# A change to a kernel

A Trainium2 kernel in raw Bass for eight cores. Each change is traced through the code before it is run; then its result is given, and at the end why.

## The inputs

From the reference program:

~~~python
D_MODEL = 1024
BATCH = 1
SEQ = 16384
DEPTH = 1
DEC_BATCH = 8
DEC_SEQ = 32
PAST_LEN = 4096
CHUNK = 64
MIX_WIDTH = D_MODEL
CONV_WIDTH = MIX_WIDTH // 2
CONV_HEADS = 8
CONV_K = 3
CONV_HIST = CONV_K - 1
POOL_WIDTH = MIX_WIDTH - CONV_WIDTH
POOL_WINDOWS = (2, 4, 8, 16)
POOL_GROUPS = len(POOL_WINDOWS)
POOL_GROUP = POOL_WIDTH // POOL_GROUPS
POOL_HIST = max(POOL_WINDOWS) - 1
IN_COLS = 3 * CONV_WIDTH + POOL_WIDTH
D_FF = 4 * D_MODEL
PLE_DIM = 256
EPS = 1e-6
kernel_name = "hybrid_conv_pool_streaming_encoder_step"
def setup_inputs(seed: int = 0) -> dict:
    key = jax.random.key(seed)
    ks = jax.random.split(key, 24)
    f32 = jnp.float32
    nrm = lambda k, s, sc: jax.random.normal(k, s, f32) * sc
    gain = lambda k, s: 1.0 + 0.05 * jax.random.normal(k, s, f32)
    return {
        "x_prompt": nrm(ks[0], (BATCH, SEQ, D_MODEL), 1.0),
        "x_sample": nrm(ks[1], (DEC_BATCH, DEC_SEQ, D_MODEL), 1.0),
        "state_conv": nrm(ks[2], (DEPTH, DEC_BATCH, CONV_HIST, CONV_WIDTH), 1.0),
        "state_pool": nrm(ks[3], (DEPTH, DEC_BATCH, POOL_HIST, POOL_WIDTH), 1.0),
        "p_prompt": nrm(ks[4], (DEPTH, BATCH, SEQ, PLE_DIM), 1.0),
        "p_sample": nrm(ks[5], (DEPTH, DEC_BATCH, DEC_SEQ, PLE_DIM), 1.0),
        "g_mix": gain(ks[6], (DEPTH, D_MODEL)),
        "w_in": nrm(ks[7], (DEPTH, D_MODEL, IN_COLS), D_MODEL ** -0.5),
        "w_conv": nrm(ks[8], (DEPTH, CONV_K, CONV_WIDTH), CONV_K ** -0.5),
        "w_pool": nrm(ks[9], (DEPTH, POOL_GROUPS, POOL_GROUP, POOL_GROUP), POOL_GROUP ** -0.5),
        "pool_scale": gain(ks[10], (DEPTH, POOL_WIDTH)),
        "w_out": nrm(ks[11], (DEPTH, MIX_WIDTH, D_MODEL), MIX_WIDTH ** -0.5),
        "g_mlp": gain(ks[12], (DEPTH, D_MODEL)),
        "w_up": nrm(ks[13], (DEPTH, D_MODEL, D_FF), D_MODEL ** -0.5),
        "w_down": nrm(ks[14], (DEPTH, D_FF, D_MODEL), D_FF ** -0.5),
        "g_ple": gain(ks[15], (DEPTH, D_MODEL)),
        "w_ple": nrm(ks[16], (DEPTH, PLE_DIM, D_MODEL), PLE_DIM ** -0.5),
        "w_ple_gate": nrm(ks[17], (DEPTH, D_MODEL, D_MODEL), D_MODEL ** -0.5),
        "g_final": gain(ks[18], (D_MODEL,)),
    }
~~~

## The kernel

This version passes the check below. Parts that the changes do not touch are left out, as marked.

~~~python
import numpy as np
import concourse.bass as bass
import concourse.mybir as mybir
from concourse.bass_utils import run_bass_kernel_spmd
F32 = mybir.dt.float32
BF16 = mybir.dt.bfloat16
AF = mybir.ActivationFunctionType
ALU = mybir.AluOpType
NCORES = 8
D = 1024
KD = 8
NPT = 2048
NSAMP = 32
NTOK = NPT + NSAMP
NHALO = 16
NT = 5
TN = NTOK // NT
TW0 = TN + NHALO
LASTP = TN - NSAMP
DFF = 4096
NB = 8
FB = DFF // NB
EPS = 1e-6
WINDOWS = (2, 4, 8, 16)
ARENA_BYTES = 212736
ZORDER = [("u", 0), ("u", 1), ("u", 2), ("u", 3), ("v", 0), ("v", 1), ("c", 0), ("c", 1), ("b", 0), ("b", 1),
          ("v", 2), ("v", 3), ("c", 2), ("c", 3), ("b", 2), ("b", 3)]
ZBASE = {"b": 0, "c": 512, "v": 1024, "u": 1536}
CHUNK_COLS = tuple(ZBASE[kind] + 128 * c for kind, c in ZORDER[::2])
CHUNK_OF = {zc: (i // 2, i % 2) for i, zc in enumerate(ZORDER)}
NCST = 16 + 64 + 68 + 32
# ... lines 32 to 34 left out
class Prog:
    ENGS = ("pe", "act", "dve", "pool", "sp")
    def __init__(self, nc):
        self.nc = nc
        self.nodes = []
        self.wr = {}
        self.rd = {}
        self.where = {}
        self.near = {}
        self._cms = []
        self.esem = {e: self._new_sem("s_" + e) for e in ("pe", "act", "dve", "pool")}
    def _new_sem(self, name):
        cm = self.nc.semaphore(name)
        h = cm.__enter__()
        self._cms.append(cm)
        return h
    def close(self):
        for cm in reversed(self._cms):
            cm.__exit__(None, None, None)
    def place(self, key, off, nbytes):
        lo, hi = off, off + nbytes
        mine = []
        for k, (a, b) in self.where.items():
            if a < hi and lo < b:
                mine.append(k)
                self.near[k].append(key)
        assert key not in self.where, key
        self.where[key] = (lo, hi)
        self.near[key] = mine
    def _note(self, engs, fns, cost, reads, writes):
        n = Node()
        n.i, n.engs, n.fns, n.cost = len(self.nodes), engs, fns, cost
        n.preds, n.succs, n.dma, n.flight, n.sem, n.table, n.store = set(), [], False, 0.0, None, None, False
# ... lines 68 to 82 left out
        return n
    def op(self, engs, fns, cost, reads=(), writes=(), table=None):
        if not isinstance(engs, tuple):
            engs = (engs,)
        if not isinstance(fns, (list, tuple)):
            fns = [fns]
        n = self._note(engs, list(fns), cost if isinstance(cost, tuple) else (cost,) * len(engs), reads, writes)
        n.table = table
        return n
    def dma(self, queue, fn, kb, reads=(), writes=(), store=False, after=()):
        n = self._note((queue,), [fn], (0.7,), reads, writes)
        n.preds.update(after)
        n.dma, n.flight, n.store = True, kb / 330.0, store
        n.sem = self._new_sem("d%d" % n.i)
        return n
    def schedule(self):
        nodes = self.nodes
        for n in nodes:
            n.preds = sorted(n.preds, key=lambda m: m.i)
            for m in n.preds:
                m.succs.append(n)
        at, t = {}, 10.0
        for n in nodes:
            if n.engs == ("pe",):
                t += n.cost[0]
                at[n.i] = t
        self.landing = {}
        for _ in range(5):
            self._pass(at, t)
            at = {n.i: self.est[n.i][1] for n in nodes if n.engs == ("pe",)}
            t = max(at.values())
            self._wires()
    def _wires(self):
# ... lines 116 to 120 left out
        while queue:
# ... lines 122 to 125 left out
            for q in active:
                left[q] -= dt / len(active)
                if left[q] < 1e-6:
# ... lines 129 to 132 left out
                    else:
                        del queue[q]
    def _pass(self, at, t):
        nodes = self.nodes
        for n in reversed(nodes):
# ... lines 138 to 149 left out
        place = {q: 0 for q in fixed}
# ... lines 151 to 157 left out
        wire, table = 0.0, None
# ... lines 159 to 208 left out
    def emit(self, block):
# ... lines 210 to 217 left out
        def run(e):
            def body(h):
                seen = {}
                for n in self.order[e]:
# ... lines 222 to 233 left out
                    for f in n.fns:
                        last = f(h)
                    last.then_inc(n.sem, 16 if n.dma else 1)
                if e == "sp":
                    for n in self.nodes:
# ... lines 239 to 246 left out
class Bump:
    def __init__(self, base, limit):
        self.p = base
        self.limit = limit
    def take(self, nbytes):
        nbytes = (nbytes + 63) // 64 * 64
        o = self.p
        self.p += nbytes
        assert self.p <= self.limit, ("SBUF arena overflow", self.p, self.limit)
        return o
def c_act(n):
    return 0.12 + 0.00094 * n
def c_dve(n):
    return 0.15 + 0.00105 * n
def c_acts(n):
    return 0.20 + 0.00097 * n
def c_dves(n):
    return 0.20 + 0.0014 * n
def c_dve2(n):
    return 0.15 + 0.0014 * n
def c_pool(n):
    return 0.12 + 0.0022 * n
def c_pools(n):
    return 0.10 + 0.00105 * n
def c_pe(n):
    return 0.0025 + n / 2400.0
def build_program(debug=False):
    nc = bass.Bass("TRN2", target_bir_lowering=False)
    def din(name, shape):
        return nc.dram_tensor(name, list(shape), F32, kind="ExternalInput").ap()
    def dout(name, shape):
        return nc.dram_tensor(name, list(shape), F32, kind="ExternalOutput").ap()
# ... lines 279 to 284 left out
    w_pool = din("w_pool", (128, 512))
    yt = dout("yt", (NT, 128, KD * TN))
    st_p = dout("st_p", (128, 68)); st_s = dout("st_s", (128, 68))
    arena_cm = nc.sbuf_tensor("arena", [128, ARENA_BYTES // 4], F32)
    arena = arena_cm.__enter__()
    ps_cms = [nc.psum_tensor("ps%d" % i, [128, 512], F32) for i in range(8)]
    PS = [cm.__enter__() for cm in ps_cms]
    pg = Prog(nc)
    def vf32(off, n):
        return arena[:, off // 4: off // 4 + n]
    def vbf(off, n):
        return arena[:, off // 4: off // 4 + n // 2].bitcast(BF16)
    ACCB = 6
    bankrot, kept = [0], {ACCB, ACCB + 1}
    def nextbank():
        while bankrot[0] % 8 in kept:
            bankrot[0] += 1
        b = bankrot[0] % 8
        bankrot[0] += 1
        return b
    per = Bump(0, ARENA_BYTES)
    W = [TW0] + [TN] * (NT - 1)
    X = []
    for t in range(NT):
        o = per.take(KD * W[t] * 4)
        X.append(vf32(o, KD * W[t]).rearrange("p (k n) -> p k n", k=KD))
        for k in range(KD):
            pg.place(("x", t, k), o + k * W[t] * 4, W[t] * 4)
    HBUF, H_o = [], []
    for i in range(3):
        H_o.append(per.take(KD * TW0 * 2))
    o = per.take(NCST * 4); cst = vf32(o, NCST); pg.place(("cst",), o, NCST * 4)
    ccol = cst[:, 0:16]
    invc = cst[:, 16:80].rearrange("p (g n) -> p g n", g=4)
    sthist = cst[:, 80:148].rearrange("p (c n) -> p c n", c=4)
    gcol = cst[:, 148:180].rearrange("p (g k) -> p g k", g=4)
    o = per.take(512); ones = vf32(o, 128); pg.place(("ones",), o, 512)
    o = per.take(64); epsb = vf32(o, 16); pg.place(("epsb",), o, 64)
    o = per.take(KD * TW0 * 4); SQA = vf32(o, KD * TW0)
    SQ = SQA.rearrange("p (k n) -> p k n", k=KD)
    for q in range(4):
        pg.place(("sq", 0, q), o + q * 2 * TW0 * 4, 2 * TW0 * 4)
    for k in range(KD):
        pg.place(("sqk", k), o + k * TW0 * 4, TW0 * 4)
    RT = []
    for i in range(4):
        o = per.take(TW0 * 4); RT.append(vf32(o, TW0)); pg.place(("rt", i), o, TW0 * 4)
    RM = []
    for t in range(NT):
        o = per.take(TN * 4); RM.append(vf32(o, TN)); pg.place(("rm", t), o, TN * 4)
    wout_o = per.take(16384)
    wout = vbf(wout_o, 8192).rearrange("p (h k n) -> p h k n", h=2, k=KD)
    for h in range(2):
        pg.place(("wout", h), wout_o + h * 8192, 8192)
    win_o = per.take(32768)
    win = vbf(win_o, 16384).rearrange("p (h k n) -> p h k n", h=8, k=KD)
    for h in range(8):
        pg.place(("win", h), win_o + h * 4096, 4096)
    R0 = per.p
    r = Bump(R0, ARENA_BYTES)
    MIX = []
    mix_o = r.p
    for w in range(2):
        o = r.take(KD * TN * 2)
        MIX.append(vbf(o, KD * TN).rearrange("p (k n) -> p k n", k=KD))
        for k in range(KD):
            pg.place(("mix", w, k), o + k * TN * 2, TN * 2)
    o = r.take(1024); wpl = vbf(o, 512).rearrange("p (g n) -> p g n", g=4); pg.place(("wpl",), o, 1024)
    class Ctx:
        pass
    def make_ctx(tag, n):
# ... lines 356 to 359 left out
        def piece(name, k, size, dt=4):
            o = c.off[name] = r.take(k * size * dt)
            for i in range(k):
                pg.place((name, tag, i), o + i * size * dt, size * dt)
            v = vf32(o, k * size) if dt == 4 else vbf(o, k * size)
            return v.rearrange("p (k n) -> p k n", k=k)
        c.U = piece("U", 4, n + 15)
# ... lines 367 to 369 left out
        c.S = piece("S", 2, n + 15)
        c.dT = piece("dT", 4, n, 2)
        c.so = vf32(so_o, 68).rearrange("p (c n) -> p c n", c=4); pg.place(("so", tag), so_o, 272)
        return c
    so_o = r.take(68 * 4)
    CP = make_ctx("p", TN)
    CS = make_ctx("s", NSAMP)
    up_o = [win_o, win_o + 16384]
    UPB = [vbf(q, 4096).rearrange("p (k n) -> p k n", k=KD) for q in up_o]
    DNB = [vbf(q + 8192, 4096).rearrange("p (k n) -> p k n", k=4) for q in up_o]
# ... lines 380 to 382 left out
    wgate = vbf(wout_o, 8192).rearrange("p (k n) -> p k n", k=KD); pg.place(("wgate",), wout_o, 16384)
    FT, TMP = [], []
    NFT, NTMP = 4, 6
# ... lines 386 to 401 left out
    PT = []
    for s in range(2):
        o = q.take(2 * TN * 2); PT.append(vbf(o, 2 * TN).rearrange("p (k n) -> p k n", k=2)); pg.place(("pT", s), o, 2 * TN * 2)
    HA = (0, 1, 0, 1, 0)
    HB = (2, 1, 0, 3, 4)
    def xs(t, k, full=False):
        return X[t][:, k, :] if full or t else X[0][:, k, NHALO:TW0]
    def hs(t, k):
        return HBUF[HB[t]][:, k, 0:TN]
    rtrot = [0]
    class Norm:
        def __init__(self, t, stage):
            self.t, self.g, self.full = t, stage, stage == 0
            self.n = W[t] if self.full else TN
        def xg(self):
            t, g, n = self.t, self.g, self.n
            i = (HA if self.full else HB)[t]
            for k in range(KD):
                pg.op("act", lambda e, k=k: e.activation(out=HBUF[i][:, k, 0:n], in_=xs(t, k, self.full), func=AF.Copy,
                                                         scale=gcol[:, g, k:k + 1]),
                      c_acts(n), reads=[("x", t, k), ("cst",)], writes=[("H", i, k)])
        def slot(self):
            if self.g == 1:
                return RM[self.t], ("rm", self.t)
            i = rtrot[0] % 4
            rtrot[0] += 1
            return RT[i][:, 0:self.n], ("rt", i)
        def first(self):
            n = self.n
            self.rt, self.rk = self.slot()
            for q in range(4):
                key, k = ("sq", 0, q), 2 * q
                def square(e, k=k):
                    if e is nc.vector:
                        return e.tensor_tensor(out=SQ[:, k:k + 2, 0:n], in0=X[0][:, k:k + 2, :], in1=X[0][:, k:k + 2, :], op=ALU.mult)
                    return e.activation(out=SQ[:, k:k + 2, 0:n], in_=X[0][:, k:k + 2, :], func=AF.Square)
                pg.op(("act", "dve"), square, (c_act(2 * n), c_dves(2 * n)), reads=[("x", 0, k), ("x", 0, k + 1)], writes=[key])
                pg.op("dve", lambda e, k=k: e.tensor_tensor(out=SQ[:, k, 0:n], in0=SQ[:, k, 0:n], in1=SQ[:, k + 1, 0:n], op=ALU.add),
                      c_dves(n), reads=[key], writes=[key])
        def quarter(self, b, q):
            n = self.n
            pg.op("pe", lambda e: e.matmul(PS[b][:, 0:n], lhsT=ones, rhs=SQ[:, 2 * q, 0:n], start=(q == 0), stop=(q == 3)), 4 * c_pe(n),
                  reads=[("ones",), ("sq", 0, q)], writes=[("ps", b)])
        def pre(self):
            t, n = self.t, self.n
            self.rt, self.rk = self.slot()
            self.src, self.sk = self.rt, self.rk
            adders = "pool" if self.full else ("pool", "dve")
            cost = lambda m: c_pool(m) if self.full else (c_pool(m), c_dves(m))
            xv = X[t] if self.full or t else X[0][:, :, NHALO:TW0]
            for h in range(2):
                base, keys = 4 * h * TW0, [("sq", 0, 2 * h), ("sq", 0, 2 * h + 1)]
                pg.op("act", lambda e, h=h, base=base: e.activation(out=SQA[:, base:base + 4 * n].rearrange("p (k n) -> p k n", k=4),
                                                                    in_=xv[:, 4 * h:4 * h + 4, :], func=AF.Square),
                      c_act(4 * n), reads=[("x", t, 4 * h + i) for i in range(4)], writes=keys)
                for m in (2 * n, n):
                    pg.op(adders, lambda e, m=m, base=base: e.tensor_tensor(out=SQA[:, base:base + m], in0=SQA[:, base:base + m],
                                                                            in1=SQA[:, base + m:base + 2 * m], op=ALU.add),
                          cost(m), reads=keys, writes=keys)
            pg.op(adders, lambda e: e.tensor_tensor(out=self.rt, in0=SQA[:, 0:n], in1=SQA[:, 4 * TW0:4 * TW0 + n], op=ALU.add),
                  cost(n), reads=[("sq", 0, q) for q in range(4)], writes=[self.rk])
        def late(self, last=True):
            top = 3 if last else 5
            t, n, b = self.t, self.n, nextbank()
            rt, rk = self.rt, self.rk = self.slot()
            ri = rk[1]
            at = lambda k: SQA[:, k * TW0:k * TW0 + n]
            for k in range(KD):
                def square(e, k=k):
                    if e is nc.scalar:
                        return e.activation(out=at(k), in_=xs(t, k), func=AF.Square)
                    return e.tensor_tensor(out=at(k), in0=xs(t, k), in1=xs(t, k), op=ALU.mult)
                pg.op(("act", "dve", "pool"), square, (c_act(n), c_dves(n), c_pool(n)), reads=[("x", t, k)], writes=[("sqk", k)])
                if 1 <= k <= top:
                    pg.op("dve", lambda e, k=k: e.tensor_tensor(out=at(0), in0=at(0), in1=at(k), op=ALU.add), c_dves(n),
                          reads=[("sqk", 0), ("sqk", k)], writes=[("sqk", 0)])
            ks = (0,) + tuple(range(top + 1, KD))
            for i, k in enumerate(ks):
                pg.op("pe", lambda e, i=i, k=k: e.matmul(PS[b][:, 0:n], lhsT=ones, rhs=at(k), start=(i == 0), stop=(i == len(ks) - 1)), 4 * c_pe(n),
                      reads=[("ones",), ("sqk", k)], writes=[("ps", b)])
            pg.op("act", lambda e: e.activation(out=rt[:, 0:1], in_=epsb[:, 0:1], func=AF.Sqrt), 0.2,
                  reads=[("tmp", i) for i in range(NTMP)], writes=[rk], table="sqrt")
            self.root(b, 1 if last else 2)
            if not last:
                pg.op("act", lambda e: e.activation(out=RT[(ri + 1) % 4][:, 0:1], in_=epsb[:, 0:1], func=AF.Sigmoid), 0.2,
                      reads=[("ps", b)], writes=[("rt", (ri + 1) % 4)], table="sigmoid")
        def root(self, b, parts):
            n, rt, rk = self.n, self.rt, self.rk
            pg.op("act", lambda e: e.activation(out=rt, in_=PS[b][:, 0:n], func=AF.Sqrt, bias=epsb[:, 0:1], scale=1.0 / D),
                  c_acts(n), reads=[("ps", b), ("epsb",)], writes=[rk], table="sqrt")
            q = (n + parts - 1) // parts
            for a in range(0, n, q):
                pg.op("dve", lambda e, a=a: e.reciprocal(out=rt[:, a:min(a + q, n)], in_=rt[:, a:min(a + q, n)]), 0.06 + 0.0065 * q,
                      reads=[rk], writes=[rk])
        def S(self):
            n, b = self.n, nextbank()
            pg.op("pe", lambda e: e.matmul(PS[b][:, 0:n], lhsT=ones, rhs=self.src, start=True, stop=True), 4 * c_pe(n),
                  reads=[("ones",), self.sk], writes=[("ps", b)])
            self.end(b)
        def end(self, b):
            n, rt, rk = self.n, self.rt, self.rk
            self.root(b, 4)
            if self.full:
                r2, r2k = self.r2, self.r2k = self.slot()
                pg.op("act", lambda e: e.activation(out=r2, in_=rt, func=AF.Square), c_act(n), reads=[rk], writes=[r2k])
        def y(self, shared=()):
            t, g, n = self.t, self.g, self.n
            for k in range(KD):
                if k in shared:
                    pg.op("act", lambda e, k=k: e.activation(out=xs(t, k), in_=xs(t, k), func=AF.Copy, scale=gcol[:, g, k:k + 1]),
                          c_acts(n), reads=[("x", t, k), ("cst",)], writes=[("x", t, k)])
                    pg.op("pool", lambda e, k=k: e.tensor_tensor(out=xs(t, k), in0=xs(t, k), in1=self.rt, op=ALU.mult),
                          c_pool(n), reads=[("x", t, k), self.rk], writes=[("x", t, k)])
                else:
                    pg.op("dve", lambda e, k=k: e.scalar_tensor_tensor(out=xs(t, k), in0=xs(t, k), scalar=gcol[:, g, k:k + 1],
                                                                       in1=self.rt, op0=ALU.mult, op1=ALU.mult),
                          c_dve2(n), reads=[("x", t, k), self.rk, ("cst",)], writes=[("x", t, k)])
                if k % 2 == 1:
                    src = X[t][:, k - 1:k + 1, NHALO:TW0] if t == 0 else X[t][:, k - 1:k + 1, :]
                    pg.dma("sp", lambda e, k=k, src=src: e.dma_start(
                        out=yt[t][:, (k - 1) * TN:(k + 1) * TN].rearrange("p (k n) -> p k n", k=2), in_=src), 2 * TN / 2.0,
                        reads=[("x", t, k - 1), ("x", t, k)], store=True)
    def segs(t):
        if t == 0:
            return [(CP, 0, TN, NHALO)]
        if t < NT - 1:
            return [(CP, 0, TN, 0)]
        return [(CP, 0, LASTP, 0), (CS, LASTP, NSAMP, 0)]
    def zmm(t, kind, c, split=False):
        b, (ch, half), zn, hi = nextbank(), CHUNK_OF[(kind, c)], W[t], HA[t]
        fns = [lambda e, k=k: e.matmul(PS[b][:, 0:zn], lhsT=win[:, ch, k, half * 128:half * 128 + 128], rhs=HBUF[hi][:, k, 0:zn],
                                       start=(k == 0), stop=(k == 7)) for k in range(KD)]
        if split:
            for k in range(KD):
                pg.op("pe", fns[k], c_pe(zn), reads=[("win", ch), ("H", hi, k)], writes=[("ps", b)])
        else:
            pg.op("pe", fns, KD * c_pe(zn), reads=[("win", ch)] + [("H", hi, k) for k in range(KD)], writes=[("ps", b)])
        return b
    def zev(t, kind, c, b):
        for seg in segs(t):
            zevac(t, kind, c, b, c % 2, N1[t], *seg)
        if t < NT - 1 and kind in ("u", "c"):
            name, buf, n = ("U", CP.U, 15) if kind == "u" else ("hcv", CP.hcv, 2)
            pg.op("act", lambda e: e.copy(out=buf[:, c, 0:n], in_=buf[:, c, TN:TN + n]), 0.22,
                  reads=[(name, "p", c)], writes=[(name, "p", c)])
    def zevac(t, kind, c, b, slot, N, C, p0, n, hist):
        T = C.tag
        mo = 0 if C is CP else LASTP
        z0 = p0 + hist
        if kind == "u":
# ... lines 552 to 598 left out
    def pmgroup(t, c):
        b = nextbank()
        ss = segs(t)
        pg.op("pe", [lambda e, C=C, n=n, mo=(0 if C is CP else LASTP): e.matmul(PS[b][:, mo:mo + n], lhsT=wpl[:, c, :], rhs=C.dT[:, c, 0:n],
                                                                               start=True, stop=True) for C, _, n, _ in ss],
              c_pe(TN), reads=[("wpl",)] + [("dT", C.tag, c) for C, _, _, _ in ss], writes=[("ps", b)])
        pg.op("act", lambda e: e.activation(out=MIX[t % 2][:, 4 + c, :], in_=PS[b][:, 0:TN], func=AF.Copy, scale=ccol[:, 12 + c:13 + c]),
              c_act(TN), reads=[("ps", b), ("cst",)], writes=[("mix", t % 2, 4 + c)])
    def addback(t, d, b):
        pg.op("dve", lambda e: e.tensor_tensor(out=xs(t, d), in0=xs(t, d), in1=PS[b][:, 0:TN], op=ALU.add), c_dve(TN),
              reads=[("ps", b), ("x", t, d)], writes=[("x", t, d)])
    def ogroup(t, d):
        b = nextbank()
        order = (4, 5, 6, 7, 0, 1, 2, 3)
        pg.op("pe", [lambda e, k=k, ki=ki: e.matmul(PS[b][:, 0:TN], lhsT=wout[:, d // 4, k, (d % 4) * 128:(d % 4) * 128 + 128],
                                                    rhs=MIX[t % 2][:, k, :], start=(ki == 0), stop=(ki == 7))
                     for ki, k in enumerate(order)], KD * c_pe(TN),
              reads=[("mix", t % 2, k) for k in range(KD)] + [("wout", d // 4)], writes=[("ps", b)])
        addback(t, d, b)
    def state_out(C, n, dst):
        T = C.tag
        pg.op("dve", lambda e: e.tensor_copy(out=C.so[:, :, 0:2], in_=C.hcv[:, :, n:n + 2]), 0.1,
              reads=[("hcv", T, c) for c in range(4)], writes=[("so", T)])
        pg.op("dve", lambda e: e.tensor_copy(out=C.so[:, :, 2:17], in_=C.U[:, :, n:n + 15]), 0.15,
              reads=[("U", T, c) for c in range(4)] + [("so", T)], writes=[("so", T)])
        pg.dma("sp", lambda e: e.dma_start(out=dst.rearrange("p (c n) -> p c n", c=4), in_=C.so), 34, reads=[("so", T)], store=True)
    def load_up(j):
        pg.dma("pool", lambda e: e.dma_start(out=UPB[j % 2], in_=w_up[j % NB].rearrange("p (k n) -> p k n", k=KD)), 2048, writes=[("up", j % 2)])
    def load_dn(j):
        pg.dma("pool", lambda e: e.dma_start(out=DNB[j % 2], in_=w_down[j % NB].rearrange("p (k n) -> p k n", k=4)), 2048, writes=[("dn", j % 2)])
    rrot = [0]
    def ugroup(j, t, w, c):
        b, rs, hi = nextbank(), rrot[0] % NTMP, HB[t]
        rrot[0] += 1
        pg.op("pe", [lambda e, k=k: e.matmul(PS[b][:, 0:TN], lhsT=UPB[j % 2][:, k, c * 128:(c + 1) * 128], rhs=hs(t, k),
                                             start=(k == 0), stop=(k == 7)) for k in range(KD)], KD * c_pe(TN),
              reads=[("up", j % 2)] + [("H", hi, k) for k in range(KD)], writes=[("ps", b)])
        pg.op("dve", lambda e: e.scalar_tensor_tensor(out=TMP[rs], in0=PS[b][:, 0:TN], scalar=0.0, in1=RM[t], op0=ALU.max, op1=ALU.mult),
              c_dve(TN), reads=[("ps", b), ("rm", t)], writes=[("tmp", rs)])
        pg.op("act", lambda e: e.activation(out=FT[w % NFT][:, c, :], in_=TMP[rs], func=AF.Square), c_act(TN),
              reads=[("tmp", rs)], writes=[("fT", w % NFT, c)])
    def dgroup(jw, t, d):
        b = nextbank()
        prs = [(j, w, k) for j, w in jw for k in range(4)]
        pg.op("pe", [lambda e, i=i, j=j, w=w, k=k: e.matmul(PS[b][:, 0:TN], lhsT=DNB[j % 2][:, k, d * 128:(d + 1) * 128],
                                                            rhs=FT[w % NFT][:, k, :], start=(i == 0), stop=(i == len(prs) - 1))
                     for i, (j, w, k) in enumerate(prs)], len(prs) * c_pe(TN),
              reads=[("fT", w % NFT, k) for _, w, k in prs] + [("dn", j % 2) for j, _ in jw], writes=[("ps", b)])
        addback(t, d, b)
    def cple(t, d):
        bp = nextbank()
        pg.op("pe", [lambda e, k=k: e.matmul(PS[bp][:, 0:TN], lhsT=wple[:, k, d * 128:(d + 1) * 128], rhs=PT[t % 2][:, k, :],
                                             start=(k == 0), stop=(k == 1)) for k in range(2)], 2 * c_pe(TN),
              reads=[("pT", t % 2), ("wple",)], writes=[("ps", bp)])
        return bp
    def cgate(t, d):
        hi, bg = HB[t], nextbank()
        pg.op("pe", [lambda e, k=k: e.matmul(PS[bg][:, 0:TN], lhsT=wgate[:, k, d * 128:(d + 1) * 128], rhs=hs(t, k),
                                             start=(k == 0), stop=(k == 7)) for k in range(KD)], KD * c_pe(TN),
              reads=[("H", hi, k) for k in range(KD)] + [("wgate",)], writes=[("ps", bg)])
        return bg
    def cmm(t, d):
        return cple(t, d), cgate(t, d)
    def cev(t, d, banks):
        (bp, bg), qs, N = banks, rrot[0] % NTMP, N3[t]
        rrot[0] += 1
        pg.op("dve", lambda e: e.tensor_tensor(out=TMP[qs], in0=PS[bg][:, 0:TN], in1=N.rt, op=ALU.mult), c_dve(TN),
              reads=[("ps", bg), N.rk], writes=[("tmp", qs)])
        pg.op("act", lambda e: e.activation(out=TMP[qs], in_=TMP[qs], func=AF.Sigmoid), c_act(TN),
              reads=[("tmp", qs)], writes=[("tmp", qs)], table="sigmoid")
        pg.op("dve", lambda e: e.tensor_tensor(out=TMP[qs], in0=PS[bp][:, 0:TN], in1=TMP[qs], op=ALU.mult), c_dve(TN),
              reads=[("ps", bp), ("tmp", qs)], writes=[("tmp", qs)])
        pg.op(("pool", "dve"), lambda e: e.tensor_tensor(out=xs(t, d), in0=xs(t, d), in1=TMP[qs], op=ALU.add), (c_pool(TN), c_dves(TN)),
              reads=[("tmp", qs), ("x", t, d)], writes=[("x", t, d)])
    def loadp(t):
        pg.dma("pool", lambda e: e.dma_start(out=PT[t % 2], in_=ppt[t].rearrange("p (k n) -> p k n", k=2)), 416,
               writes=[("pT", t % 2)])
    N1 = [Norm(t, 0) for t in range(NT)]
    N2 = [Norm(t, 1) for t in range(NT)]
    N3 = [Norm(t, 2) for t in range(NT)]
    NL = [Norm(t, 3) for t in range(NT)]
    def loadwin(h, after=()):
        return pg.dma("pool", lambda e: e.dma_start(out=win[:, h, :, :], in_=w_in[h].rearrange("p (k n) -> p k n", k=KD)), 1024,
                      writes=[("win", h)], after=after)
    def loadx(t, after):
        return [pg.dma("sp", lambda e, hf=hf: e.dma_start(out=X[t][:, 4 * hf:4 * hf + 4, :],
                                                          in_=xt[t - 1][:, 4 * hf * TN:(4 * hf + 4) * TN].rearrange("p (k n) -> p k n", k=4)),
                       4 * TN / 2.0, writes=[("x", t, 4 * hf + i) for i in range(4)], after=after) for hf in range(2)]
    pg.dma("sp", lambda e: e.dma_start(out=cst, in_=cstd), 90, writes=[("cst",)])
    wq = [loadwin(0)]
    for q in range(4):
        pg.dma("sp", lambda e, q=q: e.dma_start(out=X[0][:, 2 * q:2 * q + 2, :],
                                                in_=xt0[:, 2 * q * TW0:(2 * q + 2) * TW0].rearrange("p (k n) -> p k n", k=2)),
               1.6 * TW0, writes=[("x", 0, 2 * q), ("x", 0, 2 * q + 1)])
    pg.op("dve", lambda e: e.memset(epsb, EPS), 0.1, writes=[("epsb",)])
    pg.op("dve", lambda e: e.memset(ones, 1.0), 0.1, writes=[("ones",)])
    pg.op("act", lambda e: e.activation(out=RT[3][:, 0:1], in_=epsb[:, 0:1], func=AF.Sqrt), 0.2, reads=[("epsb",)],
          writes=[("rt", 3)], table="sqrt")
    for h in range(1, 8):
        wq.append(loadwin(h))
    pg.dma("pool", lambda e: e.dma_start(out=wpl, in_=w_pool.rearrange("p (g n) -> p g n", g=4)), 128, writes=[("wpl",)])
    wo = [pg.dma("pool", lambda e, h=h: e.dma_start(out=wout[:, h, :, :], in_=w_out[h].rearrange("p (k n) -> p k n", k=KD)), 2048,
                 writes=[("wout", h)]) for h in range(2)]
    x1 = loadx(1, [wq[1]])
    loadx(4, loadx(3, loadx(2, [wo[0]])))
    pg.op("dve", lambda e: e.tensor_copy(out=CS.hcv[:, :, 0:2], in_=sthist[:, :, 0:2]), 0.1, reads=[("cst",)],
          writes=[("hcv", "s", c) for c in range(4)])
    pg.op("dve", lambda e: e.tensor_copy(out=CS.U[:, :, 0:15], in_=sthist[:, :, 2:17]), 0.1, reads=[("cst",)],
          writes=[("U", "s", c) for c in range(4)])
    def zhold(t, lo, hi):
        held = []
        for i in range(lo, hi):
            kind, c = ZORDER[i]
            b = zmm(t, kind, c, split=(t == 0 and i == 0))
            held.append((kind, c, b))
            kept.add(b)
        return held
    def zflush(t, held):
        for kind, c, b in held:
            if t > 0 and kind == "u":
                pmgroup(t - 1, c)
            kept.discard(b)
            zev(t, kind, c, b)
    def zrun(t, lo, hi):
        for i in range(lo, hi):
            zflush(t, zhold(t, i, i + 1))
# ... lines 725 to 745 left out
    sb = nextbank()
# ... lines 747 to 749 left out
    held = zhold(0, 0, 1)
# ... lines 751 to 759 left out
    held = zhold(1, 0, 2)
# ... lines 761 to 768 left out
    L = NT - 1
# ... lines 770 to 775 left out
    def up(j, t):
        w = fw[0]
        fw[0] += 1
        for c in range(4):
            ugroup(j, t, w, c)
        return (j, w)
    def down(jw, t, mid=()):
        mid = dict(mid)
        for d in range(KD):
            dgroup(jw, t, d)
            for st in mid.get(d, ()):
                st()
    def gate(t, d):
        cev(t, d, cmm(t, d))
    N2[2].xg()
    N2[2].pre()
    a0 = up(0, 0)
    for c in range(4):
# ... lines 794 to 796 left out
    for d in range(KD):
        ogroup(L, d)
    down([a0], 0)
    pg.dma("pool", lambda e: e.dma_start(out=wgate, in_=w_gate.rearrange("p (k n) -> p k n", k=KD)), 4096, writes=[("wgate",)])
    pg.dma("pool", lambda e: e.dma_start(out=wple, in_=w_ple.rearrange("p (k n) -> p k n", k=2)), 1024, writes=[("wple",)])
    loadp(0)
    loadp(1)
# ... lines 804 to 806 left out
    N2[4].xg()
    N2[3].pre()
    down([a1], 1)
    N2[3].S()
    prev = (a2, 2)
    runs = [(j, (0, 1, 2)) for j in range(1, NB)] + [(j, (3, 4)) for j in range(3)] + [(j, (3,)) for j in range(3, NB)]
    runs += [(j, (4,)) for j in range(NB - 1, 2, -1)]
    steps = [(r, j, t) for r, (j, ts) in enumerate(runs) for t in ts]
    A = next(i for i, (r, j, t) in enumerate(steps) if t == 3)
    def after(r):
        j = 0 if r < 0 else runs[r][0]
        for k, _ in runs[r + 1:]:
            if k % 2 == j % 2:
                return None if k == j else k
        return None
    mids = {}
    def at(i, d, f):
        mids.setdefault(i, {}).setdefault(d, []).append(f)
    for g in range(3):
        i = A + 4 * g
        at(i, 7, N3[g].S)
        for d in range(KD):
            at(i + 1 + d // 4, 2 * (d % 4) + 1, lambda g=g, d=d: gate(g, d))
        at(i + 3, 7, NL[g].S)
    i = A + 12
    at(i, 4, N3[3].S)
    for d, (k, w) in enumerate(((0, 5), (0, 7), (1, 1), (1, 3), (1, 5), (1, 7), (2, 1), (2, 3))):
        at(i + k, w, lambda d=d: gate(3, d))
    at(i + 2, 3, NL[3].pre)
    at(i + 3, 3, NL[3].S)
    for i, (r, j, t) in enumerate(steps):
        a = up(j, t)
        if (i + 1 == len(steps) or steps[i + 1][0] != r) and after(r) is not None:
            load_up(after(r))
        if i == 1:
            N2[4].pre()
        if i == 3:
            N2[4].S()
        q = i - A
        g, ph = q // 4, q % 4
        if 0 <= q:
            if ph == 0:
                if 0 < g < 4:
                    NL[g - 1].y(range(KD))
                    if g + 1 < NT:
                        loadp(g + 1)
                if g < 3:
                    N3[g].xg()
                    N3[g].pre()
            elif ph == 3 and g < 3:
                NL[g].pre()
        down([prev[0]], prev[1], mids.get(i, {}))
        if i == A + 15:
            NL[3].y(range(KD))
        if i == 0 or steps[i - 1][0] != r:
            if after(r - 1) is not None:
                load_dn(after(r - 1))
        if i == A + 11:
            N3[3].xg()
            N3[3].pre()
        prev = (a, t)
    down([prev[0]], prev[1])
    N3[4].xg()
    held = []
    for d in range(6):
        held.append(cgate(4, d))
        kept.add(held[d])
    N3[4].late(last=False)
    for d in range(KD):
        bp = cple(4, d)
        if d >= 6:
            held.append(cgate(4, d))
        cev(4, d, (bp, held[d]))
        kept.discard(held[d])
    NL[4].late()
    NL[4].y((1, 4, 7))
    pg.schedule()
    if debug:
        return pg
    with nc.Block() as block:
        pg.emit(block)
    pg.close()
    for cm in reversed(ps_cms):
        cm.__exit__(None, None, None)
    arena_cm.__exit__(None, None, None)
    return nc
def _cst(core, w_conv, pool_scale, sconv, spool, gains):
    out = np.empty((128, NCST), np.float32)
    out[:, 0:12] = w_conv.reshape(12, 128).T
    out[:, 12:16] = pool_scale.reshape(4, 128).T
    for g, w in enumerate(WINDOWS):
        cnt = np.minimum(np.arange(16) + 1, w) if core == 0 else np.full(16, w)
        out[:, 16 + 16 * g:32 + 16 * g] = (1.0 / cnt.astype(np.float32))[None, :]
    hist = np.concatenate([sconv, spool], axis=0).reshape(17, 4, 128)
    out[:, 80:148] = hist.transpose(2, 1, 0).reshape(128, 68)
    out[:, 148:180] = np.stack(gains).reshape(32, 128).T
    return out
def _rows(w, k):
    return np.ascontiguousarray(w.reshape(k, 128, -1).transpose(1, 0, 2).reshape(128, -1))
def kernel(x_prompt, x_sample, state_conv, state_pool, p_prompt, p_sample, g_mix, w_in, w_conv,
# ... lines 907 to 921 left out
    for c in range(NCORES):
# ... lines 923 to 925 left out
        m["xt0"] = _rows(np.concatenate([halo, tok[:TN]], axis=0).T, KD)
        m["xt"] = np.stack([_rows(tok[t * TN:(t + 1) * TN].T, KD) for t in range(1, NT)])
        pt = np.concatenate([ppr[c * NPT:(c + 1) * NPT], psmp[c]], axis=0)
        m["ppt"] = np.stack([_rows(pt[t * TN:(t + 1) * TN].T, 2) for t in range(NT)])
# ... lines 930 to 937 left out
    def state(a):
        return np.ascontiguousarray(a.reshape(128, 4, 17).transpose(2, 1, 0).reshape(17, 512))
    last = state(rs[NCORES - 1]["st_p"])
# ... lines 941 to 944 left out
~~~

## The check

Each version is built for the chip and then run in the instruction-level simulator with its race detector on. The run must end, and the outputs must be finite and agree with the reference within bounds. A version can fail by a data race, a semaphore race, a deadlock, NaN or inf, wrong values, a read of memory that it has not written, or a refusal by the build. The simulator fills memory that was never written with NaN and refuses most reads of bytes that still belong to an earlier tile.

## Change 1, to the kernel above

~~~diff
--- before.py
+++ after.py
@@ -460,31 +460,37 @@
                           cost(m), reads=keys, writes=keys)
             pg.op(adders, lambda e: e.tensor_tensor(out=self.rt, in0=SQA[:, 0:n], in1=SQA[:, 4 * TW0:4 * TW0 + n], op=ALU.add),
                   cost(n), reads=[("sq", 0, q) for q in range(4)], writes=[self.rk])
-        def late(self, last=True):
-            top = 3 if last else 5
+        def late(self):
+            top = 5
             t, n, b = self.t, self.n, nextbank()
             rt, rk = self.rt, self.rk = self.slot()
             ri = rk[1]
-            at = lambda k: SQA[:, k * TW0:k * TW0 + n]
             for k in range(KD):
-                def square(e, k=k):
-                    if e is nc.scalar:
-                        return e.activation(out=at(k), in_=xs(t, k), func=AF.Square)
-                    return e.tensor_tensor(out=at(k), in0=xs(t, k), in1=xs(t, k), op=ALU.mult)
-                pg.op(("act", "dve", "pool"), square, (c_act(n), c_dves(n), c_pool(n)), reads=[("x", t, k)], writes=[("sqk", k)])
+                self.square(k, ("act", "dve", "pool"))
                 if 1 <= k <= top:
-                    pg.op("dve", lambda e, k=k: e.tensor_tensor(out=at(0), in0=at(0), in1=at(k), op=ALU.add), c_dves(n),
-                          reads=[("sqk", 0), ("sqk", k)], writes=[("sqk", 0)])
+                    pg.op(("dve", "pool"), lambda e, k=k: e.tensor_tensor(out=self.at(0), in0=self.at(0), in1=self.at(k), op=ALU.add),
+                          (c_dves(n), c_pool(n)), reads=[("sqk", 0), ("sqk", k)], writes=[("sqk", 0)])
             ks = (0,) + tuple(range(top + 1, KD))
             for i, k in enumerate(ks):
-                pg.op("pe", lambda e, i=i, k=k: e.matmul(PS[b][:, 0:n], lhsT=ones, rhs=at(k), start=(i == 0), stop=(i == len(ks) - 1)), 4 * c_pe(n),
-                      reads=[("ones",), ("sqk", k)], writes=[("ps", b)])
+                self.onesum(b, k, i == 0, i == len(ks) - 1)
             pg.op("act", lambda e: e.activation(out=rt[:, 0:1], in_=epsb[:, 0:1], func=AF.Sqrt), 0.2,
                   reads=[("tmp", i) for i in range(NTMP)], writes=[rk], table="sqrt")
-            self.root(b, 1 if last else 2)
-            if not last:
-                pg.op("act", lambda e: e.activation(out=RT[(ri + 1) % 4][:, 0:1], in_=epsb[:, 0:1], func=AF.Sigmoid), 0.2,
-                      reads=[("ps", b)], writes=[("rt", (ri + 1) % 4)], table="sigmoid")
+            self.root(b, 2)
+            pg.op("act", lambda e: e.activation(out=RT[(ri + 1) % 4][:, 0:1], in_=epsb[:, 0:1], func=AF.Sigmoid), 0.2,
+                  reads=[("ps", b)], writes=[("rt", (ri + 1) % 4)], table="sigmoid")
+        def at(self, k):
+            return SQA[:, k * TW0:k * TW0 + self.n]
+        def square(self, k, engs):
+            t, n = self.t, self.n
+            cost = {"act": c_act(n), "dve": c_dves(n), "pool": c_pool(n)}
+            def square(e):
+                if e is nc.scalar:
+                    return e.activation(out=self.at(k), in_=xs(t, k), func=AF.Square)
+                return e.tensor_tensor(out=self.at(k), in0=xs(t, k), in1=xs(t, k), op=ALU.mult)
+            pg.op(engs, square, tuple(cost[e] for e in engs), reads=[("x", t, k)], writes=[("sqk", k)])
+        def onesum(self, b, k, start, stop):
+            pg.op("pe", lambda e: e.matmul(PS[b][:, 0:self.n], lhsT=ones, rhs=self.at(k), start=start, stop=stop), 4 * c_pe(self.n),
+                  reads=[("ones",), ("sqk", k)], writes=[("ps", b)])
         def root(self, b, parts):
             n, rt, rk = self.n, self.rt, self.rk
             pg.op("act", lambda e: e.activation(out=rt, in_=PS[b][:, 0:n], func=AF.Sqrt, bias=epsb[:, 0:1], scale=1.0 / D),
@@ -504,6 +510,34 @@
             if self.full:
                 r2, r2k = self.r2, self.r2k = self.slot()
                 pg.op("act", lambda e: e.activation(out=r2, in_=rt, func=AF.Square), c_act(n), reads=[rk], writes=[r2k])
+        def finish(self, b, pooled):
+            t, g, n = self.t, self.g, self.n
+            rt, rk = self.slot()
+            pg.op("act", lambda e: e.activation(out=rt[:, 0:1], in_=epsb[:, 0:1], func=AF.Sqrt), 0.2,
+                  reads=[("tmp", i) for i in range(NTMP)], writes=[rk], table="sqrt")
+            for k in pooled:
+                pg.op("act", lambda e, k=k: e.activation(out=xs(t, k), in_=xs(t, k), func=AF.Copy, scale=gcol[:, g, k:k + 1]),
+                      c_acts(n), reads=[("x", t, k), ("sqk", k), ("cst",)], writes=[("x", t, k)])
+            h = n // 2
+            pg.op("act", lambda e: e.activation(out=PS[b][:, 0:n], in_=PS[b][:, 0:n], func=AF.Sqrt, bias=epsb[:, 0:1], scale=1.0 / D),
+                  c_acts(n), reads=[("ps", b), ("epsb",)], writes=[("ps", b)], table="sqrt")
+            for a in (0, h):
+                pg.op("dve", lambda e, a=a: e.reciprocal(out=PS[b][:, a:a + h], in_=PS[b][:, a:a + h]), 0.06 + 0.0065 * h,
+                      reads=[("ps", b)], writes=[("ps", b)])
+            pg.op("act", lambda e: e.copy(out=rt, in_=PS[b][:, 0:n]), c_act(n), reads=[("ps", b)], writes=[rk])
+            for k in range(KD):
+                if k in pooled:
+                    pg.op("pool", lambda e, k=k: e.tensor_tensor(out=xs(t, k), in0=xs(t, k), in1=rt, op=ALU.mult),
+                          c_pool(n), reads=[("x", t, k), rk], writes=[("x", t, k)])
+                else:
+                    pg.op("dve", lambda e, k=k: e.scalar_tensor_tensor(out=xs(t, k), in0=xs(t, k), scalar=gcol[:, g, k:k + 1],
+                                                                       in1=PS[b][:, 0:n], op0=ALU.mult, op1=ALU.mult),
+                          c_dve(n), reads=[("x", t, k), ("ps", b), ("cst",)], writes=[("x", t, k)])
+            for ks in ((0, 1), (2, 3), (4, 5), (6,), (7,)):
+                lo, hi = ks[0], ks[-1] + 1
+                pg.dma("sp", lambda e, lo=lo, hi=hi: e.dma_start(
+                    out=yt[t][:, lo * TN:hi * TN].rearrange("p (k n) -> p k n", k=hi - lo), in_=X[t][:, lo:hi, :]), (hi - lo) * TN / 2.0,
+                    reads=[("x", t, k) for k in ks], store=True)
         def y(self, shared=()):
             t, g, n = self.t, self.g, self.n
             for k in range(KD):
@@ -659,17 +693,19 @@
         return bg
     def cmm(t, d):
         return cple(t, d), cgate(t, d)
-    def cev(t, d, banks):
+    def cev(t, d, banks, inps=False):
         (bp, bg), qs, N = banks, rrot[0] % NTMP, N3[t]
         rrot[0] += 1
         pg.op("dve", lambda e: e.tensor_tensor(out=TMP[qs], in0=PS[bg][:, 0:TN], in1=N.rt, op=ALU.mult), c_dve(TN),
               reads=[("ps", bg), N.rk], writes=[("tmp", qs)])
         pg.op("act", lambda e: e.activation(out=TMP[qs], in_=TMP[qs], func=AF.Sigmoid), c_act(TN),
               reads=[("tmp", qs)], writes=[("tmp", qs)], table="sigmoid")
-        pg.op("dve", lambda e: e.tensor_tensor(out=TMP[qs], in0=PS[bp][:, 0:TN], in1=TMP[qs], op=ALU.mult), c_dve(TN),
-              reads=[("ps", bp), ("tmp", qs)], writes=[("tmp", qs)])
-        pg.op(("pool", "dve"), lambda e: e.tensor_tensor(out=xs(t, d), in0=xs(t, d), in1=TMP[qs], op=ALU.add), (c_pool(TN), c_dves(TN)),
-              reads=[("tmp", qs), ("x", t, d)], writes=[("x", t, d)])
+        out, key = (PS[bp][:, 0:TN], ("ps", bp)) if inps else (TMP[qs], ("tmp", qs))
+        pg.op("dve", lambda e: e.tensor_tensor(out=out, in0=PS[bp][:, 0:TN], in1=TMP[qs], op=ALU.mult), c_dve(TN),
+              reads=[("ps", bp), ("tmp", qs)], writes=[key])
+        pg.op("dve" if inps else "pool" if t == NT - 1 else ("pool", "dve"),
+              lambda e: e.tensor_tensor(out=xs(t, d), in0=xs(t, d), in1=out, op=ALU.add),
+              c_dve(TN) if inps else c_pool(TN) if t == NT - 1 else (c_pool(TN), c_dves(TN)), reads=[key, ("x", t, d)], writes=[("x", t, d)])
     def loadp(t):
         pg.dma("pool", lambda e: e.dma_start(out=PT[t % 2], in_=ppt[t].rearrange("p (k n) -> p k n", k=2)), 416,
                writes=[("pT", t % 2)])
@@ -830,10 +866,10 @@
         at(i + 3, 7, NL[g].S)
     i = A + 12
     at(i, 4, N3[3].S)
-    for d, (k, w) in enumerate(((0, 5), (0, 7), (1, 1), (1, 3), (1, 5), (1, 7), (2, 1), (2, 3))):
+    for d, (k, w) in enumerate(((0, 5), (0, 6), (0, 7), (1, 1), (1, 2), (1, 4), (1, 5), (1, 7))):
         at(i + k, w, lambda d=d: gate(3, d))
-    at(i + 2, 3, NL[3].pre)
-    at(i + 3, 3, NL[3].S)
+    at(i + 2, 0, NL[3].pre)
+    at(i + 2, 7, NL[3].S)
     for i, (r, j, t) in enumerate(steps):
         a = up(j, t)
         if (i + 1 == len(steps) or steps[i + 1][0] != r) and after(r) is not None:
@@ -855,9 +891,9 @@
                     N3[g].pre()
             elif ph == 3 and g < 3:
                 NL[g].pre()
-        down([prev[0]], prev[1], mids.get(i, {}))
         if i == A + 15:
             NL[3].y(range(KD))
+        down([prev[0]], prev[1], mids.get(i, {}))
         if i == 0 or steps[i - 1][0] != r:
             if after(r - 1) is not None:
                 load_dn(after(r - 1))
@@ -868,18 +904,29 @@
     down([prev[0]], prev[1])
     N3[4].xg()
     held = []
-    for d in range(6):
+    def hold4(d):
         held.append(cgate(4, d))
         kept.add(held[d])
-    N3[4].late(last=False)
+    for d in range(2):
+        hold4(d)
+    N3[4].late()
+    for d in range(2, 6):
+        hold4(d)
+    N, sb = NL[4], None
     for d in range(KD):
-        bp = cple(4, d)
-        if d >= 6:
-            held.append(cgate(4, d))
-        cev(4, d, (bp, held[d]))
+        cev(4, d, (cple(4, d), held[d]), inps=d >= 6)
         kept.discard(held[d])
-    NL[4].late()
-    NL[4].y((1, 4, 7))
+        if d < 2:
+            hold4(6 + d)
+        N.square(d, ("act", "pool") if d < 4 else ("act",))
+        if d == 4:
+            sb = nextbank()
+            kept.add(sb)
+        if d >= 4:
+            N.onesum(sb, d - 4, d == 4, False)
+    for k in range(4, KD):
+        N.onesum(sb, k, False, k == 7)
+    N.finish(sb, (1, 3, 5))
     pg.schedule()
     if debug:
         return pg
~~~

### Trace

1. Hunks in diff order.
   - `late` loses `last` and fixes `top = 5`. Its squares move to `square` and its PE matmuls to `onesum`, and its adders become `("dve", "pool")`.
   - `at`, `square` and `onesum` are new methods over SQA, keys `("sqk", k)` and a PSUM bank.
   - `finish` is new: Sqrt and reciprocal in place in PSUM, a copy to an RT slot, scaling of X[4], and five stores.
   - `cev` gains `inps`, which puts the product in PS[bp]. For tile 4 the other adds go to Pool.
   - The tile 3 gates, `NL[3].pre`, `NL[3].S` and `NL[3].y` move earlier.
   - The tail is rebuilt: gate holds around `late`, squares and sums of NL[4] inside the d loop, then `N.finish(sb, (1, 3, 5))`.

   Lines of `_note`, `_pass`, `_wires`, `emit`, `body`, `run` and `zevac` are partly left out. The printed interface is that dependencies come from the declared keys.

2. `late`. Its only call left is `N3[4].late()`. Stage 2 gives `full` False and n = TN = 2080/5 = 416. Squares fill k = 0..7, and adders fold 1..5 into slot 0. Then ks = (0, 6, 7), so `onesum` runs with start at 0 and stop at 7. All eight terms are counted once. The adders read only SBUF, so Pool is legal. Each add names `("sqk", 0)` as read and written, so the chain stays ordered across DVE and Pool. Every operand stays in its own partitions.

3. `square` as method and local name. `self.square(k, ...)` resolves to the method, while the inner `def square(e)` is local to it. `cost` is a dict over the three engines and becomes a tuple of matching length. For `("act",)`, `op` receives a one-tuple. `self.at(k)` equals the former slice. The `at(i, d, f)` in `build_program` is a different name and is untouched.

4. Do the bank counts close? Call the first gate's bank 0, with no reserved bank left. Gates 0 and 1 take 0 and 1, `late` takes 2 (not kept), and gates 2..5 take 3, 4, 5, 6.
   - d=0: cple takes 7, bank 0 is discarded, gate 6 takes 0.
   - d=1: cple skips 1 and takes 2, bank 1 is discarded, gate 7 takes 7.
   - d=2: cple 1. d=3: cple 2. d=4: cple 3, then banks 3, 4 and 5 have been discarded and `sb` takes 4, kept.
   - d=5: cple 5. d=6: cple 6, and gate bank 0 is discarded. d=7: cple skips 7 and takes 0.

   At most six of these banks are kept, as in the old tail with its six holds, so `nextbank` cannot spin where it did not before. Reusing bank 2 for cple follows the reads of `root` through `("ps", b)`.

5. Is the accumulation in `sb` intact? It opens at d=4 with k=0, start True. Then k=1, 2, 3 come at d=5, 6, 7, then k=4..7 with stop at 7. The interleaved cple groups are in banks 5, 6 and 0. The Trainium skill says `first_mm` clears bits only in its own bank, so bank 4 keeps its sum. Square k is traced before its sum: square 0 at d=0, square 7 at d=7. The NL[4] squares overwrite SQA slots that N3[4]'s matmuls read, and `("sqk", k)` orders that.

6. `cev` with `inps`. For d = 6 and 7, DVE reads PS[bp] and SBUF TMP and writes PS[bp] in fp32: one PSUM tensor input and a 4-byte output. The next DVE op adds PS[bp] to x, declared by `key`. For d < 6 Pool reads TMP and x, both SBUF. No Pool operand touches PSUM. `square(d)` reads `("x", 4, d)` after the add wrote it.

7. Tile 3 moves. A..A+5 alternate tiles 3 and 4, A+6..A+10 are tile 3, and A+11..A+15 are tile 4. At A+11, down of (7, 3) completes x of tile 3, then N3[3].xg and pre follow. N3[3].S is at A+12, d=4, and the first gate comes at d=5. The eight gates end at A+13, d=7. NL[3].pre is at A+14, d=0, and S at A+14, d=7. y is now traced at the head of A+15, after S in trace order, so rt and x are final. PT[1] for tile 3 was loaded at A+8 and loadp(4) goes to PT[0].

8. RT slots. N3[4] uses slot ri, and its dummy Sigmoid writes column 0 of slot ri+1. `finish` takes that same ri+1. Its dummy Sqrt, the full copy and the Pool reads all name `rk`. N3[4].rt in slot ri is not touched. The moved tile 3 norms still take slots in rotation, and their keys order the reuse.

9. `finish`, arithmetic. Sqrt covers 0:416, and reciprocals run at a = 0 and 208, width 208, covering all 416 columns. Pooled k = 1, 3, 5 get the gain on ACT and then rt on Pool. The other five get the gain and PS in one DVE op, whose tensor inputs are one SBUF and one PSUM. The pooled scaling writes x after the square read it, ordered by the x key. Stores (0,1), (2,3), (4,5), (6,), (7,) cover eight slices of width TN, each after both writers. This is one more DMA semaphore than before, roughly 100 in all.

10. Who else reads `sb` at the end? ACT's `e.copy(out=rt, in_=PS[b][:, 0:n])` and DVE's five products both read bank 4 once the second reciprocal is done. Both declare only a read of `("ps", b)`. Neither writes it, so no value depends on their order and no byte is raced. The Trainium skill warns, however, that on the chip ACT and DVE reads of one bank and quadrant at the same time raise `PSUM_COLLISION` and spoil data. Whether the unseen part of `_note` orders readers of a bank, and whether the detector counts two readers, is not printed. This remains the one open hazard. It does not alter simulated values.

11. Weighing. Keys, banks, slots, extents and engine legality all close on printed lines, and no wait can be circular since each dependency points to an earlier node. The riskiest new access is the paired ACT and DVE read of `sb`. Both follow the reciprocals through `("ps", b)`, which closes any write-read race, while the bank collision between readers stays possible. The forecast is a pass, with a bank conflict as the alternative.

Verdict before the run: it passes the check (chance of passing: 75 in 100).

### Result

The version failed with a data race.

~~~text
PsumBankConflict: PSUM bank conflict (core 0): DVE READ(ps0) and the earlier Activation READ(ps0) both use PSUM bank 0, partitions 0-31, and nothing orders them: the earlier instruction is Activation instruction #508 and engine DVE is only synchronized with Activation instructions through #507.
Prior Instruction I-1751 : ACT TensorCopy out=[dt.float32@arena_set+27040:[[53184, 128], [1, 416]]] in=[dt.float32@ps0_set:[[512, 128], [1, 416]]]  update:S[s_act]++1
Current Instruction I-3876 : DVE TensorScalarPtr out=[dt.float32@arena_set+13440:[[53184, 128], [1, 416]]] in=[dt.float32@arena_set+13440:[[53184, 128], [1, 416]], dt.float32@arena_set+22124:[[53184, 128], [1, 1]], dt.float32@ps0_set:[[512, 128], [1, 416]]] op0=AluOpType.mult reverse0=False op1=AluOpType.mult reverse1=False apply_transpose=False is_tensor_scalar_addr=False is_scalar_tensor_tensor=True is_tensor_tensor_scan=False negate_second_output=False  update:S[s_dve]++1
~~~

## Trying a fix

Step 10 found it: in `finish`, Activation instruction #508 is `e.copy(out=rt, ...)` reading ps0, the bank `sb`. The DVE product also reads ps0, with Activation waits only through #507. Adding `rk` to the product's reads makes every DVE product wait for that copy.

~~~diff
--- before.py
+++ after.py
@@ -533,5 +533,5 @@
                     pg.op("dve", lambda e, k=k: e.scalar_tensor_tensor(out=xs(t, k), in0=xs(t, k), scalar=gcol[:, g, k:k + 1],
                                                                        in1=PS[b][:, 0:n], op0=ALU.mult, op1=ALU.mult),
-                          c_dve(n), reads=[("x", t, k), ("ps", b), ("cst",)], writes=[("x", t, k)])
+                          c_dve(n), reads=[("x", t, k), ("ps", b), rk, ("cst",)], writes=[("x", t, k)])
             for ks in ((0, 1), (2, 3), (4, 5), (6,), (7,)):
                 lo, hi = ks[0], ks[-1] + 1
~~~

The copy writes `rk`, and all five DVE products now read it, so whichever one is scheduled first waits for the copy. The products share one engine, and `sb` stays kept, so no later group enters that bank. The new edge points to an earlier node and cannot close a circle; no space or semaphore is added. The changed schedule could expose another conflict in left-out lines, a small risk. Chance of passing: 91 in 100.

The patched version passed the check.

The pass confirms that ordering the copy before the five DVE products ends the reported bank conflict; the patched version was not run on a chip. It cures the fault: the products access no byte of `rt`, so `rk` is there for order alone. That a declared write and a later declared read of one key become a wait rests on lines of `_note` and `emit` that are left out; the pass bears it out. It gives up the overlap of the copy with the products, which was the fault itself. Passing `rt` as `in1`, with `rk` declared in place of `("ps", b)`, would also keep the products out of the bank.

## Why change 1 failed

The deciding rule comes from the Trainium skill's PSUM page: two engines must not use one bank and quadrant at the same time, even when both only read. The simulator applies it to reads against reads as well.

Before the change, `root` had ACT as the bank's only reader. It wrote the root to `rt`, and the reciprocals and products then worked on SBUF.

A chip would be exposed too: the page measured ScalarE-read with VectorE-read raising the collision error, mostly with wrong data. This kernel was not run on one.

The trace in hindsight. Step 10 found the exact pair and weighed it wrongly: "Neither writes it, so no value depends on their order and no byte is raced." That assumes a race needs a writer, although the rule it cites includes reads against reads. The result counts such a pair as a data race.

Step 11's "which closes any write-read race" is true of the reciprocals, and the step names the collision between readers. Its slip is to forecast a pass with those readers unordered. The copy and the products name `("ps", b)` only among their reads, and no write of that key stands between them, so nothing printed supplied an order. The patched version gets it from the copy's write of `rk`.

The bank numbers of step 4 are relative to an assumed start, so its bank 4 for `sb` does not contradict the message's `ps0`.

To carry over. When a change makes a second engine read or write a PSUM bank in a quadrant that another engine uses, check that something orders the two accesses, even when both are reads. Two entries under `reads` for the same bank key gave no order here.
